# A change to a kernel

A Trainium2 kernel in raw Bass. Each change is traced through the code before it is run; then its result is given, and at the end why.

## The inputs

From the reference program:

~~~python
D_MODEL = 1024
BATCH = 1
SEQ = 512
DEPTH = 1
MEM_LEN = 256
CONV_WIDTH = D_MODEL // 2
CONV_K = 3
ATT_HEADS = 8
HEAD_DIM = 64
ATT_WIDTH = ATT_HEADS * HEAD_DIM
KV_GROUPS = 2
Q_PER_KV = ATT_HEADS // KV_GROUPS
KV_WIDTH = KV_GROUPS * HEAD_DIM
MIX_WIDTH = CONV_WIDTH + ATT_WIDTH
CMP_BLOCK = 32
CMP_STRIDE = 16
CMP_HIDDEN = 256
SLC_BLOCK = 64
N_SELECT = 16
WINDOW = 512
Q_BLOCK = 128
ROPE_THETA = 10000.0
X_HEADS = 4
X_HEAD_DIM = D_MODEL // X_HEADS
D_FF = -(-8 * D_MODEL // (3 * 256)) * 256
EPS = 1e-6
FORCE = 1e4
W_IN_COLS = 3 * CONV_WIDTH + ATT_WIDTH + 6 * KV_WIDTH + 3 * ATT_HEADS
GRID_W = 64
MEM_TOKENS = 256
MLSTM_HEADS = 4
MLSTM_QK_DIM = 64
MLSTM_V_DIM = 128
MLSTM_CHUNK = 64
MLSTM_CONV = 5
NA_HEADS = 8
NA_HEAD_DIM = 32
NA_WIN_ROWS = 8
NA_WIN_COLS = 16
MEM_HEADS = 4
MEM_HEAD_DIM = 64
N_BRANCH = 3
D_FF_2 = 4 * D_MODEL
MLSTM_QK_W = MLSTM_HEADS * MLSTM_QK_DIM
MLSTM_V_W = MLSTM_HEADS * MLSTM_V_DIM
NA_W = NA_HEADS * NA_HEAD_DIM
def setup_inputs(seed=0):
    out = dict(first_inputs(seed))
    for name, value in second_inputs(seed + 1).items():
        if name != "x":
            out[name + "_2"] = value
    return out
def setup_inputs(seed=0):
    import zlib
    import numpy as np
    out = dict(_drawn_inputs(seed))
    spreads = {}
    factors = {'pe_kc': 4.69,
     'conv_b_2': 8.0,
     'b_igate_2': 40.398,
     'g_mlstm_2': 3.849,
     'g_na_q_2': 8.0,
     'g_na_k_2': 8.0,
     'rpb_2': 48.682,
     'g_mem_2': 8.0,
     'g_mem_q_2': 8.0,
     'g_mem_k_2': 8.0}
    for name, (base, spread) in spreads.items():
        noise = np.random.default_rng([zlib.crc32(name.encode()), seed]).standard_normal(out[name].shape)
        drawn = base * np.exp(spread * noise) if base else spread * noise
        out[name] = __import__('jax').numpy.asarray(drawn.astype(out[name].dtype))
    for name, factor in factors.items():
        out[name] = (out[name] * factor).astype(out[name].dtype)
    return out
~~~

## The kernel

This version passes the check below. Parts that the changes do not touch are left out, as marked.

~~~python
from contextlib import ExitStack
import numpy as np
import concourse.bass as bass
from concourse import mybir
F32 = mybir.dt.float32
F32R = mybir.dt.float32r
I32 = mybir.dt.int32
ALU = mybir.AluOpType
ACT = mybir.ActivationFunctionType
X = mybir.AxisListType.X
P = 128
D, S, MEM = 1024, 512, 256
KT, ST, MT = D // P, S // P, MEM // P
EPS = 1e-6
HD = 64
GROUPS, PER_GROUP = 2, 4
CMP, CSTRIDE = 32, 16
NCMP = (S - CMP) // CSTRIDE + 1
CHID = 256
XH, XD = 4, 256
# ... lines 21 to 27 left out
NH, ND = 8, 32
GW = 64
NWIN = 16
ROFF, COFF = 15, 31
LH, LQ, LV = 4, 64, 128
MH, MD = 4, 64
# ... lines 34 to 36 left out
COL = {}
_n = 0
for _name, _rows in VECS:
    COL[_name] = _n
    _n += _rows
NCOL = _n
class Chunk:
    def __init__(self, group, srcs, kts, cols, split=True):
        self.group, self.srcs, self.kts, self.cols, self.split = group, srcs, kts, cols, split
        self.tiles = []
class Group:
    def __init__(self, name, mode, readers):
        self.name, self.mode, self.readers = name, mode, readers
        self.chunks, self.tiles = [], []
class Plan:
    def __init__(self):
# ... lines 53 to 59 stand in the diff
        self.turn += 1
        before = self.bank_owner.get(bank)
# ... lines 62 to 76 left out
    def columns(self, name, w, cols, readers="A"):
        g = self.group(name, "T", readers)
        for c0 in cols:
            c = Chunk(g, [(0, 8, 0, 256, w[:, c0:c0 + 256])], list(range(8)), 256)
            for m in range(2):
                c.tiles.append((self.tile(g), True, True, m, list(range(8))))
            self.chunk(g, c)
    def rows(self, name, w, c0, halves, ntok, readers="A", k0=0, kts=8):
        g = self.group(name, "N", readers)
        for half in range(halves):
            tiles = [self.tile(g) for _ in range(ntok)]
            ks = list(range(kts))
            parts = [ks[i:i + 4] for i in range(0, kts, 4)]
            for i, part in enumerate(parts):
                r0 = (k0 + part[0]) * P
                src = w[r0:r0 + len(part) * P, c0 + 512 * half:c0 + 512 * half + 512]
                c = Chunk(g, [(0, len(part), 0, 512, src)], part, 512)
                for j, n in enumerate(tiles):
                    c.tiles.append((n, i == 0, i == len(parts) - 1, j, part))
                self.chunk(g, c)
def make_plan(a):
    p = Plan()
    w_in = a["w_in"]
    p.rows("q", w_in, 1536, 1, 4)
    p.rows("kv", w_in, 2304, 1, 4)
    p.columns("kcvc", w_in, [2048], readers="V")
    g = p.group("gates", "G", "A")
# ... lines 104 to 112 stand in the diff
        for i in range(2):
            c = Chunk(g, [(0, 8, 0, 256, a["w1_" + name][i * 1024:(i + 1) * 1024, :])], list(range(8)), 256,
                      split=False)
# ... lines 116 to 124 stand in the diff
        g = p.group(f"gu{s}", "T", "A")
# ... lines 126 to 141 left out
    p.rows("memkv", a["w_mem_kv_2"], 0, 1, 2)
    p.rows("v2", w2, 512, 1, 4)
# ... lines 144 to 152 stand in the diff
        c = Chunk(g, [(0, 4, 0, 256, a["w_proj_mlstm_2"][:, cs]), (4, 6, 0, 256, a["w_proj_na_2"][:, cs]),
# ... lines 154 to 162 left out
    rank = 0
# ... lines 164 to 169 left out
class Own:
    def __init__(self, eng, chain):
        self.eng, self.chain, self.count = eng, chain, {}
    def tell(self, ins, sem):
        self.count[sem.name] = self.count.get(sem.name, 0) + 1
        ins.then_inc(sem, 1)
        self.eng.wait_ge(sem, self.count[sem.name])
    def link(self, ins):
        self.tell(ins, self.chain)
def norm_tiles():
    out, base = [], 0
    for phase, ntok, banks, kt0, gain in (
            ("x", ST, 2, 0, COL["norm_mix_pre"]), ("mem", MT, 2, 0, COL["norm_mem"]),
            ("att", ST, 1, 4, COL["norm_attn_out"]), ("hx", ST, 2, 0, COL["norm_x_pre"]),
            ("hf", ST, 2, 0, COL["norm_ffn_pre"]), ("h2", ST, 2, 0, COL["g_mix_2"]),
            ("mem2", MT, 2, 0, COL["g_mem_2"]), ("hm", ST, 1, 0, COL["g_mlstm_2"]),
            ("hna", ST, 1, 4, None), ("h4", ST, 2, 0, COL["g_ffn_2"])):
# ... lines 187 to 190 left out
def program(nc, a, out):
    plan = make_plan(a)
    G = plan.groups
    NT = norm_tiles()
    ntile = {(t[0], t[1]): i for i, t in enumerate(NT)}
    splits = [c for c in plan.chunks if c.split]
    split_rank = {c.n: i + 1 for i, c in enumerate(splits)}
    with ExitStack() as ctx:
        def sb(name, shape, dt=F32):
            return ctx.enter_context(nc.sbuf_tensor(name, shape, dt))
        def sem(name):
            return ctx.enter_context(nc.semaphore(name))
        h = sb("h", [P, ST, D])
        xTh, xTl = sb("xT_high", [P, KT, S], F32R), sb("xT_low", [P, KT, S], F32R)
        raw = sb("raw", [P, RAW, CW])
        wh, wl = sb("w_high", [P, HL, CW], F32R), sb("w_low", [P, HL, CW], F32R)
        stage = sb("stage", [P, 2, D])
        qbuf = sb("qbuf", [P, 2, S])
        junk = sb("junk", [P, D], mybir.dt.bfloat16)
        ident = sb("ident", [P, P])
        ones = sb("ones", [P, P])
        antident = sb("antident", [P, P])
        gcol = sb("gcol", [P, NCOL])
        rms = sb("rms", [P, 64])
        gates = sb("gates", [P, ST, 24])
# ... lines 216 to 219 left out
        eps_col = sb("eps_col", [P, 1])
# ... lines 221 to 225 left out
        def at(name, off, shape, dt=F32):
            size = 4
            for n in shape[1:]:
                size *= n
            assert off + size <= arena_bytes, name
            return nc.alloc_sbuf_tensor_at(name, shape, dt, offset=arena_at + off)
        zT = at("zT", 0, [P, 4, S + 2])
        bgT = at("bgT", 8256, [P, 4, S])
        memTh, memTl = at("memT_high", 0, [P, KT, MEM], F32R), at("memT_low", 8192, [P, KT, MEM], F32R)
        fk, fv = (at("blocks_k", 16448, [P, CMP // 2, GROUPS * NCMP]),
# ... lines 236 to 242 stand in the diff
        ynat = at("ynat", 32832, [P, ST, D])
        qxT = at("qxT", 32832, [P, KT, S])
# ... lines 245 to 251 stand in the diff
        hidk = at("hidk", o, [P, 2, GROUPS * NCMP])
# ... lines 253 to 297 left out
        bank = [ctx.enter_context(nc.psum_tensor(f"bank{i}", [P, S], F32)) for i in range(8)]
        TB, SB = (bank[4], bank[5]), (bank[6], bank[7])
# ... lines 300 to 303 left out
        dense_done, dense_a, dense_v = sem("dense_done"), sem("dense_evac_act"), sem("dense_evac_dve")
        act_chain, dve_chain, pool_chain = sem("act_chain"), sem("dve_chain"), sem("pool_chain")
        x_in, rows_in_s, pe_in_s, pos_in = sem("x_in"), sem("vectors_in"), sem("pe_in_done"), sem("pos_in")
        w2_in, gpost_in, mem_in, mem2_in = sem("w2_in"), sem("gpost_in"), sem("mem_in"), sem("mem2_in")
# ... lines 308 to 311 left out
        q_ready, hi_done, lo_done, h_ready = sem("q_ready"), sem("hi_done"), sem("lo_done"), sem("h_ready")
        vec_tr, vec_col = sem("vec_transposed"), sem("vec_columns")
        qn_in, rot_ready, rot_tr, qkT_ready = sem("qn_in"), sem("rot_ready"), sem("rot_transposed"), sem("qkT_ready")
        rope_ang, rope_sin, rope_ready = sem("rope_angle"), sem("rope_sine"), sem("rope_ready")
        conv_y, conv_sq, conv_ss, conv_rms, conv_q, conv_hi, conv_lo = (
            sem("conv_y"), sem("conv_square"), sem("conv_sum"), sem("conv_rms"), sem("conv_q"),
            sem("conv_hi"), sem("conv_lo"))
# ... lines 319 to 321 left out
        c_scores, c_shift, c_exp, c_tr, c_trin, c_out, c_used = (
            sem("c_scores"), sem("c_shifted"), sem("c_exp"), sem("c_tr"), sem("c_tr_in"), sem("c_out"), sem("c_used"))
        s_done, s_taken, s_max, s_exp, pt_done, pt_a, pt_v, pv_done, o_taken = (
            sem("s_done"), sem("s_taken"), sem("s_max"), sem("s_exp"), sem("pt_done"), sem("pt_act"), sem("pt_dve"),
            sem("pv_done"), sem("o_taken"))
        x_scores, x_max, x_exp, x_norm, x_tr, x_pta, x_ptv, x_out, x_hi, x_lo = (
# ... lines 328 to 334 stand in the diff
            sem("gr_lin"), sem("gr_exp"), sem("gr_ln"), sem("gr_max"), sem("gr_em"), sem("gr_tr"), sem("gr_col"),
# ... lines 336 to 348 left out
        y_q, y_hi, y_lo, out_done = sem("y_q"), sem("y_hi"), sem("y_lo"), sem("out_done")
# ... lines 350 to 356 stand in the diff
            if c.ends:
                eng.wait_ge(dense_done, c.tiles[-1][0] + 1)
            else:
                eng.wait_ge(chunk_used, c.rank)
        def group_used(eng, name):
            used(eng, G[name].chunks[-1])
# ... lines 363 to 368 stand in the diff
            return ap.broadcast_to(shape)
        @block.sync
        def _(sp):
            xv = a["x"].rearrange("(j p) d -> p j d", p=P)
            sp.dma_start(h[:, :, :], xv).then_inc(x_in, 16)
            r = 0
            for name, n in VECS:
# ... lines 376 to 378 left out
                sp.dma_start(rows_in[r:r + n, :], src).then_inc(rows_in_s, 16)
                r += n
            sp.wait_ge(pad_zero, 1)
            for o in (0, 64 + NH * ROFF * COFF):
                sp.dma_start(rpb_pad[0:1, o:o + 64], rpb_zero[0:1, :]).then_inc(pad_in, 16)
            sp.dma_start(rpb_pad[0:1, 64:64 + NH * ROFF * COFF],
                         a["rpb_2"].rearrange("h r c -> (h r c)").rearrange("(o n) -> o n", o=1)).then_inc(pad_in, 16)
            ps = a["positions"]
            sp.wait_ge(const_ready, 1)
            for j in range(ST):
                sp.dma_start(posi[:, j:j + 1], bass.AP(ps.tensor, j * P, [[1, P], [1, 1]])).then_inc(pos_in, 16)
            sp.dma_start(posi[0:NCMP, 4:5], bass.AP(ps.tensor, CMP - 1, [[CSTRIDE, NCMP], [1, 1]]),
                         allow_slow_non_contiguous=True).then_inc(pos_in, 16)
            for i, n in enumerate(("pe_kc", "pe_vc")):
                for g in range(2):
                    sp.dma_start(pe_in[:, i, g, :], a[n]).then_inc(pe_in_s, 16)
# ... lines 395 to 402 stand in the diff
                "proj2_1": lambda: gates_back(0),
                "proj2_2": lambda: gates_back(1),
                "proj2_3": lambda: gates_back(2),
# ... lines 406 to 412 stand in the diff
                    sp.wait_ge(h_ready, after[1])
                sp.dma_start(gpost[:, :], a[name].rearrange("(o d) -> o d", o=1).broadcast_to([P, D]))\
                    .then_inc(gpost_in, 16)
            def second_block_loads():
                sp.wait_ge(h_ready, 12)
                sp.dma_start(mem_nat2[:, :, :], a["mem_2"].rearrange("(j p) d -> p j d", p=P)).then_inc(mem2_in, 16)
# ... lines 419 to 430 left out
            def gates_back(cp):
                if cp == 0:
                    sp.wait_ge(m_out, MH)
                    for e in range(2):
                        sp.wait_ge(spill_out[e], 16 * 12)
                for i in (2 * cp, 2 * cp + 1):
                    if i >= 2:
                        sp.wait_ge(y_q, i - 1)
# ... lines 439 to 479 left out
        def _(pool):
# ... lines 481 to 506 left out
            def low_parts(upto):
                while done[0] < len(splits) and splits[done[0]].n <= upto:
                    c = splits[done[0]]
                    done[0] += 1
                    if c.group.mode == "I":
                        r = (split_rank[c.n] - 1) % HL
                        used(pool, splits[done[0] - 1 - HL])
                        own.link(pool.tensor_copy(wh[:, r, 0:8 * P], bc(small[:, 94:95], [P, 8 * P])))
                        own.tell(pool.tensor_copy(wl[:, r, 0:8 * P], bc(small[:, 94:95], [P, 8 * P])), spread_zero)
# ... lines 516 to 522 stand in the diff
            low_parts(G["if"].chunks[-1].n)
            pool.wait_ge(h_ready, 12)
# ... lines 525 to 583 left out
        def _(act):
            own = Own(act, act_chain)
            done = [0]
            def high(upto):
                while done[0] < len(splits) and splits[done[0]].n <= upto:
                    r = done[0]
                    c = splits[r]
                    done[0] += 1
                    act.wait_ge(raw_in[c.n % RAW], loaded[c.n])
                    if r >= HL:
                        used(act, splits[r - HL])
                    if c.group.mode == "I":
                        act.wait_ge(spread_zero, 1)
                    own.tell(act.copy(split_slot(c, wh), split_slot(c, raw)), wh_done)
            def stat(key, src, width):
                i = STATS.index(key)
                r = rms[:, i:i + 1]
                own.link(act.activation(junk[:, 0:width], src, ACT.Square, accum_out=r))
                own.tell(act.activation(r, r, ACT.Sqrt, bias=eps_col[:, 0:1], scale=1.0 / width), rms_done)
            def hi(i):
                if NT[i][0] in FREE:
                    group_used(act, FREE[NT[i][0]])
                for b in range(NT[i][2]):
                    r = NT[i][3] + b
                    dst, n = turned(i, b, 0)
                    act.wait_ge(q_ready, r + 1)
                    own.tell(act.copy(dst, qbuf[:, r % 2, 0:n * P].rearrange("p (k t) -> p k t", k=n)), hi_done)
            def norm(phase, ntok, width):
                for j in range(ntok):
                    src = SOURCES[phase]
                    stat((phase, j), src[:, j, :], width)
                    if j:
                        hi(ntile[phase, j - 1])
                hi(ntile[phase, ntok - 1])
            def evac(group, write, between=None):
                g = G[group]
                for c in g.chunks:
                    high(c.n + 1)
                    for n, first, last, m, ks in c.tiles:
                        if last and "A" in plan.tiles[n][2]:
                            act.wait_ge(dense_done, n + 1)
                            write(g.tiles.index(n), tile_bank(n))
                    if between:
                        between(c)
# ... lines 628 to 638 left out
            evac("kv", lambda t, src: own.tell(act.copy(kvn[:, t, :], src[:, :]), dense_a))
            evac("kcvc", None)
# ... lines 641 to 649 stand in the diff
                act.activation(hidk[:, m, :], src[:, 0:GROUPS * NCMP], ACT.Silu), dense_a))
            def hidv_out(m, src):
                v = src[:, 0:GROUPS * NCMP].rearrange("p (g j) -> p g j", g=GROUPS)
                for g in range(GROUPS):
# ... lines 654 to 678 stand in the diff
                    act.wait_ge(s_max, s + 1)
                    for br in range(2):
                        own.tell(act.activation(prob[:, s % 2, br, 0:n], prob[:, s % 2, br, 0:n], ACT.Exp,
                                                bias=small[:, 4 * (s % 2) + br:4 * (s % 2) + br + 1],
                                                scale=HD ** -0.5,
                                                accum_out=small[:, 8 + 2 * (s % 4) + br:9 + 2 * (s % 4) + br]), s_exp)
                if s >= 1:
# ... lines 686 to 688 left out
                    if i >= 2:
# ... lines 690 to 695 stand in the diff
                g = G[group]
                last = g.tiles[-4:]
                for c in g.chunks:
                    high(c.n + 1)
                    for n, first, lastc, j, ks in c.tiles:
# ... lines 701 to 703 left out
                        if "A" in plan.tiles[n][2]:
                            act.wait_ge(dense_done, n + 1)
                            own.tell(act.copy(ynat[:, j, 512 * half:512 * half + 512], tile_bank(n)[:, :]), dense_a)
                        if half == 1:
                            if "V" in plan.tiles[n][2]:
                                evacuated(act, n)
# ... lines 710 to 730 stand in the diff
                    act.wait_ge(x_out, 2 * hd + dt + 1)
                    own.tell(act.copy(xTh[:, 2 * hd + dt, :], bank[2 + dt][:, :]), x_hi)
# ... lines 733 to 753 left out
            for s in range(3):
                for c in G[f"gu{s}"].chunks:
                    high(c.n + 1)
                    n = c.tiles[0][0]
                    act.wait_ge(dense_done, n + 1)
# ... lines 759 to 926 left out
        def _(dve):
            own = Own(dve, dve_chain)
            def xn(phase, j, width):
                i = ntile[phase, j]
                k = STATS.index((phase, j))
                dve.wait_ge(rms_done, k + 1)
                own.link(dve.reciprocal(rms[:, k:k + 1], rms[:, k:k + 1]))
                if i >= 2:
                    dve.wait_ge(tr_done, NT[i - 2][3] + NT[i - 2][2])
                own.tell(dve.tensor_scalar(stage[:, i % 2, 0:width], SOURCES[phase][:, j, :], rms[:, k:k + 1], None,
                                           ALU.mult), xn_ready)
            def ql(phase, j):
                i = ntile[phase, j]
                first, gain = NT[i][3], NT[i][5]
                for b in range(NT[i][2]):
                    r = first + b
                    _, n = turned(i, b, 1)
                    dve.wait_ge(tr_done, r + 1)
                    src = TB[r % 2][:, 0:n * P].rearrange("p (k t) -> p k t", k=n)
                    q = qbuf[:, r % 2, 0:n * P].rearrange("p (k t) -> p k t", k=n)
                    if gain is None:
                        own.tell(dve.tensor_copy(q, src), q_ready)
                    else:
                        gv = gcol[:, gain + 4 * b:gain + 4 * b + n]
                        own.tell(dve.tensor_tensor(q, src, bc(gv[:, :, None], [P, n, P]), ALU.mult), q_ready)
                for b in range(NT[i][2]):
                    r = first + b
                    dst, n = turned(i, b, 1)
                    top, _ = turned(i, b, 0)
                    dve.wait_ge(hi_done, r + 1)
                    q = qbuf[:, r % 2, 0:n * P].rearrange("p (k t) -> p k t", k=n)
                    own.tell(dve.tensor_tensor(dst, q, top.bitcast(F32), ALU.subtract), lo_done)
            def norm(phase, ntok, width):
                for j in range(ntok):
                    xn(phase, j, width)
                    if j:
                        ql(phase, j - 1)
                ql(phase, ntok - 1)
            def tile_in(name, t):
                n = G[name].tiles[t]
                dve.wait_ge(dense_done, n + 1)
                return tile_bank(n)
# ... lines 969 to 1027 left out
            for i, f in enumerate((fk, fv)):
                src = tile_in("kcvc", i)
                for g in range(GROUPS):
                    ps = slice(HD * g, HD * g + HD)
                    for odd in range(2):
                        s = src[ps, odd:odd + 1]
                        tokens = bass.AP(s.tensor, s.offset, [[s.ap[0][0], HD], [2, CMP // 2], [CSTRIDE, NCMP]])
                        ins = dve.tensor_tensor(f[HD * odd:HD * odd + HD, :, g * NCMP:(g + 1) * NCMP], tokens,
                                                bc(peT[ps, i, odd::2, None], [HD, CMP // 2, NCMP]), ALU.add)
# ... lines 1037 to 1069 stand in the diff
                ps = slice(32 * hh, 32 * hh + 32)
                own.tell(dve.tensor_copy(vbd[ps, :, hh, :], TB[1][ps, 0:P].rearrange("p (g d) -> p g d", g=GROUPS)),
# ... lines 1072 to 1080 left out
                                       bc(sinT[0:NCMP, 4, None, :].rearrange("p h (a d) -> p h a d", a=2),
                                          [NCMP, GROUPS, 2, 32]), ALU.mult))
# ... lines 1083 to 1088 stand in the diff
                if c:
# ... lines 1090 to 1111 left out
            for s in range(len(ITEMS) + 2):
# ... lines 1113 to 1132 left out
                if s >= 2:
# ... lines 1134 to 1143 left out
                    for br in range(2):
                        ins = dve.scalar_tensor_tensor(out=y, in0=bank[3][:, br * HD:(br + 1) * HD],
# ... lines 1146 to 1151 stand in the diff
                dve.wait_ge(rms_done, k + 1)
                dve.wait_ge(gpost_in, 16 * gains)
                own.link(dve.reciprocal(rms[:, k:k + 1], rms[:, k:k + 1]))
# ... lines 1155 to 1170 stand in the diff
                    c = it % 2
# ... lines 1172 to 1439 left out
        def _(pe):
# ... lines 1441 to 1444 left out
            def turn(phase, j):
                i = ntile[phase, j]
                pe.wait_ge(xn_ready, i + 1)
                for b in range(NT[i][2]):
                    r = NT[i][3] + b
                    if r >= 2:
                        pe.wait_ge(q_ready, r - 1)
                    src = hna[:, j, :] if phase == "hna" else stage[:, i % 2, 512 * b:512 * b + 512]
                    transpose_blocks(TB[r % 2], src, 2 if phase == "hna" else 4).then_inc(tr_done, 1)
# ... lines 1454 to 1457 left out
            def dense(name, xh, xl, ntok=S):
                for c in G[name].chunks:
                    for k in range(len(c.tiles)):
                        product(c, k, xh, xl, ntok)
            def product(c, k_tile, xh, xl, ntok=S, piece=None):
                if True:
# ... lines 1464 to 1476 left out
                    for n, first, last, m, ks in c.tiles[k_tile:k_tile + 1]:
# ... lines 1478 to 1491 left out
                        elif g.mode == "N":
                            for q, k in enumerate(ks):
                                js = slice(m * P, (m + 1) * P)
                                mm = three(ps[:, :], xh[:, k, js], xl[:, k, js], ch[:, q, :], cl[:, q, :],
                                           first and q == 0, last and q == len(ks) - 1)
                        else:
                            for q, k in enumerate(ks):
# ... lines 1499 to 1501 left out
                                mm = three(ps[:, 0:ntok], ch[:, k, cs], cl[:, k, cs], xh[:, k, 0:ntok],
# ... lines 1503 to 1505 left out
                        if last:
# ... lines 1507 to 1512 stand in the diff
            def turned_ready(phase, ntok):
                i = ntile[phase, ntok - 1]
                pe.wait_ge(lo_done, NT[i][3] + NT[i][2])
            def low_all(phase):
                turned_ready(phase, ST if phase not in ("mem", "mem2") else MT)
# ... lines 1518 to 1521 left out
            for i in range(2):
                mm = pe.transpose(SB[1][:, P + CMP * i:P + CMP * (i + 1)], pe_in[:, i, :, :].rearrange(
                    "p g d -> p (g d)"), ident[0:CMP, 0:CMP])
            mm.then_inc(vec_tr, 1)
# ... lines 1526 to 1528 left out
            def turn_rot(r):
                pe.wait_ge(rot_ready, r + 1)
                if r >= 2:
                    pe.wait_ge(qkT_ready, r - 1)
                transpose_blocks(TB[r % 2], qrot[:, r % 2, :], 4 if r < 4 else 2).then_inc(rot_tr, 1)
            dense("q", xTh, xTl)
            dense("kv", xTh, xTl)
            turn_rot(0), turn_rot(1)
# ... lines 1537 to 1560 stand in the diff
                              start=m == 0, stop=m == 1)
            for g in range(GROUPS):
                for m in range(2):
                    mm = pe.matmul(TB[1][:, g * HD:(g + 1) * HD], hidv[:, m, g, :, :].rearrange("p r j -> p (r j)"),
                                   w2v[:, m, :], start=m == 0, stop=m == 1)
            mm.then_inc(cmp_kv, 1)
# ... lines 1567 to 1570 left out
            for c in range(ST):
                if c:
                    pe.wait_ge(c_shift, c)
                for g in range(GROUPS):
                    for t in range(PER_GROUP):
                        ps = slice(HD * g, HD * g + HD)
                        o = t * NCMP
# ... lines 1578 to 1583 stand in the diff
                for g in range(GROUPS):
                    mm = pe.transpose(TB[0][:, g * P:(g + 1) * P],
                                      pc[:, c % 2, 4 * g:4 * g + 4, :].rearrange("p h j -> p (h j)"), ident[:, :])
                mm.then_inc(c_tr, 1)
                pe.wait_ge(c_trin, c + 1)
                if c:
                    pe.wait_ge(c_used, c)
                for g in range(GROUPS):
                    mm = pe.matmul(bank[3][:, g * 256:(g + 1) * 256], pcT[:, g, :],
                                   vbd[:, g, :, :].rearrange("p r d -> p (r d)"), start=True, stop=True)
# ... lines 1594 to 1599 stand in the diff
                    for br in range(2):
                        if s:
                            pe.wait_ge(s_taken, 2 * s - 1 + br)
# ... lines 1603 to 1608 stand in the diff
                    for br, evac_sem in ((0, pt_a), (1, pt_v)):
# ... lines 1610 to 1613 left out
                if s >= 2:
                    i = s - 2
                    qt, g, t = ITEMS[i]
                    pe.wait_ge(pt_a, i + 1)
                    pe.wait_ge(pt_v, i + 1)
                    if i:
                        pe.wait_ge(o_taken, i)
                    for br in range(2):
                        for k in range(qt + 1):
                            mm = pe.matmul(bank[3][:, br * HD:(br + 1) * HD], probT[:, i % 2, br, k, :],
                                           kvn[:, k, 256 * br + P + HD * g:256 * br + P + HD * g + HD],
                                           start=k == 0, stop=k == qt)
                    mm.then_inc(pv_done, 1)
            for j in range(ST):
                turn("att", j)
# ... lines 1629 to 1638 stand in the diff
                evacuated(pe, n)
            for it in range(XH * ST + 2):
                if it < XH * ST:
# ... lines 1642 to 1644 left out
                    for k in range(2):
                        mm = pe.matmul(SB[it % 2][:, 0:MEM], qxT[:, 2 * hd + k, qt * P:(qt + 1) * P],
                                       kxT[:, 2 * hd + k, :], start=k == 0, stop=k == 1)
                    mm.then_inc(x_scores, 1)
                if 1 <= it <= XH * ST:
# ... lines 1650 to 1657 left out
                    mm.then_inc(x_tr, 1)
# ... lines 1659 to 1843 left out
~~~

## The check

Each version is built for the chip and then run in the instruction-level simulator with its race detector on. The run must end, and the outputs must be finite and agree with the reference within bounds. A version can fail by a data race, a semaphore race, a deadlock, NaN or inf, wrong values, a read of memory that it has not written, or a refusal by the build. The simulator fills memory that was never written with NaN and refuses most reads of bytes that still belong to an earlier tile. The race detector takes semaphore waits and drains, with what follows from them, as order. Queue order serves between TensorE's matmuls and transposes, except in the row-tile case below; on another engine it does not order a compute instruction's write after an earlier compute instruction's read, whatever the distance. It also counts as data races, when nothing orders them, two engines on one PSUM bank and 32-partition quadrant, reads included; two matmuls from different row tiles of one tiling mode into one bank and quadrant; and two Pool instructions in which different Q7 cores both read or both write the same 16 partitions, the cores being counted from each operand's start partition. A wait on an engine's compute instruction covers its earlier compute instructions. Most reads of SBUF or PSUM bytes last written under another tensor's name are refused, padding included.

## Change 1, to the kernel above

~~~diff
--- before.py
+++ after.py
@@ -53,7 +53,9 @@
         self.groups, self.chunks, self.tiles = {}, [], []
         self.bank_owner = {}
         self.banks, self.turn = (0, 1, 2, 3), 0
-        self.rank = {"A": 0, "V": 0, "H": 0}
+        self.rank = {"A": 0, "V": 0, "H": 0, "X": 0}
+    def use(self, *banks):
+        self.banks, self.turn = banks, 0
     def tile(self, g):
         n = len(self.tiles)
         bank = self.banks[self.turn % len(self.banks)]
@@ -104,9 +106,6 @@
     c = Chunk(g, [(0, 8, 0, 24, w_in[:, 2816:2840])], list(range(8)), 24)
     c.tiles.append((p.tile(g), True, True, 0, list(range(8))))
     p.chunk(g, c)
-    p.columns("bg", w_in, [0, 256])
-    p.columns("cg", w_in, [512, 768])
-    p.columns("xin", w_in, [1024, 1280], readers="V")
     for name in ("kc", "vc"):
         g = p.group("cmp_" + name, "C", "A")
         tiles = [p.tile(g), p.tile(g)]
@@ -116,9 +115,16 @@
             for m, n in enumerate(tiles):
                 c.tiles.append((n, i == 0, i == 1, m, [8 * i + k for k in range(8)]))
             p.chunk(g, c)
+    p.use(0, 1)
+    p.columns("bg", w_in, [0, 256])
+    p.columns("cg", w_in, [512, 768])
+    p.columns("xin", w_in, [1024, 1280], readers="V")
+    p.columns("kx", a["w_kv_x"], [0, 256, 512, 768])
+    p.use(0, 1, 2, 3)
     p.rows("out", a["w_out"], 0, 2, 4)
-    p.columns("kx", a["w_kv_x"], [0, 256, 512, 768])
-    p.rows("vx", a["w_kv_x"], 1024, 2, 2)
+    p.use(0, 1)
+    p.rows("vx", a["w_kv_x"], 1024, 2, 2, readers="X")
+    p.use(0, 1, 2, 3)
     p.columns("qx", a["w_q_x"], [0, 256, 512, 768])
     p.rows("ox", a["w_o_x"], 0, 2, 4)
     for s, (k0, n) in enumerate(((0, 8), (8, 8), (16, 6))):
@@ -144,9 +150,9 @@
     p.rows("o2", w2, 1024, 1, 4)
     p.rows("naqk", w2, 1552, 1, 4)
     p.rows("navq", w2, 2064, 1, 4)
-    p.banks = (0, 1)
+    p.use(0, 1)
     p.columns("gate2", w2, [2576 + b * D + cp * 256 for cp in range(4) for b in range(3)])
-    p.banks = (0, 1, 2, 3)
+    p.use(0, 1, 2, 3)
     for cp in range(4):
         g = p.group(f"proj2_{cp}", "T", "V")
         cs = slice(cp * 256, cp * 256 + 256)
@@ -236,7 +242,7 @@
                   at("blocks_v", 20448, [P, CMP // 2, GROUPS * NCMP]))
         prob = at("prob", 16448, [P, 2, 2, S])
         probT = at("probT", 24640, [P, 2, 2, ST, P])
-        kxT, vx = at("kxT", 16448, [P, KT, MEM]), at("vx", 24640, [P, MT, D])
+        kxT, vx = at("kxT", 69696, [P, KT, MEM]), at("vx", 24640, [P, MT, D])
         qT = at("qT", 32832, [P, PER_GROUP, S])
         kT = at("kT", 41024, [P, 2, S])
         kvn = at("kvn", 45120, [P, ST, S])
@@ -245,7 +251,7 @@
         yatt = at("yatt", 53312, [P, ST, S])
         qn = at("qn", 53312, [P, 2, S])
         qrot = at("qrot", 57408, [P, 2, S])
-        mem_nat = at("mem_nat", 53312, [P, MT, D])
+        mem_nat = at("mem_nat", 61504, [P, MT, D])
         xprob, xprobT = at("xprob", 53312, [P, 2, MEM]), at("xprobT", 55360, [P, MT, S])
         silu = at("silu", 53312, [P, 2, S])
         o = 61504
@@ -328,7 +334,7 @@
             sem("x_scores"), sem("x_max"), sem("x_exp"), sem("x_norm"), sem("x_tr"), sem("x_pt_act"),
             sem("x_pt_dve"), sem("x_out"), sem("x_hi"), sem("x_lo"))
         hid_q, hid_hi, hid_lo = sem("hid_q"), sem("hid_hi"), sem("hid_lo")
-        spread_zero = sem("spread_zero")
+        spread_zero, vx_taken = sem("spread_zero"), sem("vx_taken")
         n_raw, n_norm, n_tr, n_in, n_copied = sem("n_raw"), sem("n_norm"), sem("n_tr"), sem("n_ready"), sem("n_copied")
         qk_conv, qk_ready = sem("qk_conv"), sem("qk_ready")
         gr_lin, gr_exp, gr_ln, gr_max, gr_em, gr_tr, gr_col, gr_neg = (
@@ -350,7 +356,7 @@
         block = ctx.enter_context(nc.Block())
         def evacuated(eng, n):
             for r, rank in plan.tiles[n][2].items():
-                eng.wait_ge({"A": dense_a, "V": dense_v, "H": hid_q}[r], rank)
+                eng.wait_ge({"A": dense_a, "V": dense_v, "H": hid_q, "X": vx_taken}[r], rank)
         def tile_bank(n):
             return bank[plan.tiles[n][0]]
         def used(eng, c):
@@ -363,6 +369,14 @@
         gate_tiles = [(c, k) for c in G["gate2"].chunks for k in range(2)]
         L_PIECES, A_PIECES = 16, 2
         assert 2 * LH * L_PIECES + NH * ST * A_PIECES == 8 * len(gate_tiles)
+        def pieces(*names):
+            return [(c, k, q) for name in names for c in G[name].chunks for k in range(2) for q in range(8)]
+        early, middle, late = pieces("bg"), pieces("cg", "xin"), pieces("kx")
+        CONV_AT, MEM_AT, KX_AT = 17, 20, 24
+        def cmp_pieces(c):
+            return early[8 * c:8 * c + 8]
+        def item_pieces(s):
+            return middle[4 * s:4 * s + 4] if s < 16 else late[8 * (s - KX_AT):8 * (s - KX_AT) + 8] if s >= KX_AT else []
         def na_piece(s):
             return 2 * LH * L_PIECES + s * A_PIECES
         def bc(ap, shape):
@@ -395,8 +409,8 @@
             for t, n in ((w2k, "w2_kc"), (w2v, "w2_vc")):
                 sp.dma_start(t[:, :, :], a[n].rearrange("(m p) d -> p m d", p=P)).then_inc(w2_in, 16)
             before = {
-                "cmp_kc": lambda: late_mem(),
-                "kx": lambda: post_gain("norm_mix_post", None),
+                "kx": lambda: late_mem(),
+                "out": lambda: post_gain("norm_mix_post", None),
                 "ox": lambda: post_gain("norm_x_post", ("h", 4)),
                 "gu2": lambda: post_gain("norm_ffn_post", ("h", 8)),
                 "qk2": lambda: second_block_loads(),
@@ -406,7 +420,7 @@
                 "out2": lambda: gates_back(3),
             }
             def late_mem():
-                sp.wait_ge(qkT_ready, 8)
+                sp.wait_ge(c_used, ST)
                 sp.dma_start(mem_nat[:, :, :], a["mem"].rearrange("(j p) d -> p j d", p=P)).then_inc(mem_in, 16)
             def post_gain(name, after):
                 if after:
@@ -516,7 +530,7 @@
                     pool.wait_ge(wh_done, split_rank[c.n])
                     own.tell(pool.tensor_tensor(split_slot(c, wl), split_slot(c, raw), split_slot(c, wh).bitcast(F32),
                                                 ALU.subtract), wl_done)
-            low_parts(G["xin"].chunks[-1].n)
+            low_parts(G["gates"].chunks[-1].n)
             pool.wait_ge(qkT_ready, 8)
             own.link(pool.memset(vbd[:, :, :, :], 0.0))
             own.tell(pool.memset(hidv[:, :, :, :, :], 0.0), hid_zero)
@@ -641,9 +655,6 @@
             evac("gates", lambda t, src: own.tell(
                 act.activation(gates[:, :, :], src[:, 0:4 * 24].rearrange("p (j c) -> p j c", j=4), ACT.Sigmoid),
                 dense_a))
-            evac("bg", lambda t, src: own.tell(act.copy(bgT[:, t, :], src[:, :]), dense_a))
-            evac("cg", lambda t, src: own.tell(act.copy(zT[:, t, 2:S + 2], src[:, :]), dense_a))
-            evac("xin", None)
             act.wait_ge(qkT_ready, 8)
             act.wait_ge(hid_zero, 1)
             evac("cmp_kc", lambda m, src: own.tell(
@@ -654,25 +665,36 @@
                     ins = act.activation(hidv[:, m, g, :, 0:NCMP], bc(v[:, g, None, :], [P, 4, NCMP]), ACT.Silu)
                     own.tell(ins, dense_a) if g == GROUPS - 1 else own.link(ins)
             evac("cmp_vc", hidv_out)
-            for ct in range(4):
+            copy_out = {"bg": lambda t, src: act.copy(bgT[:, t, :], src[:, :]),
+                        "cg": lambda t, src: act.copy(zT[:, t, 2:S + 2], src[:, :]),
+                        "kx": lambda t, src: act.copy(kxT[:, t, :], src[:, 0:MEM])}
+            def pieces_out(ps):
+                for c, k, q in ps:
+                    if k == q == 0:
+                        high(c.n + 1)
+                    if q == 7 and c.group.name in copy_out:
+                        n = c.tiles[k][0]
+                        act.wait_ge(dense_done, n + 1)
+                        own.tell(copy_out[c.group.name](c.group.tiles.index(n), tile_bank(n)), dense_a)
+            def conv_square(ct):
                 act.wait_ge(conv_y, ct + 1)
                 own.tell(act.activation(stage[:, ct // 2, (ct % 2) * S:(ct % 2) * S + S], bgT[:, ct, :], ACT.Square),
                          conv_sq)
-            act.wait_ge(conv_ss, 1)
-            own.tell(act.activation(stage[:, 0, 0:S], SB[1][:, :], ACT.Sqrt, bias=eps_col[:, 0:1],
-                                    scale=1.0 / 512), conv_rms)
-            group_used(act, "xin")
-            for ct in range(4):
-                act.wait_ge(conv_q, ct + 1)
-                own.tell(act.copy(xTh[:, ct, :], qbuf[:, ct % 2, :]), conv_hi)
-            act.wait_ge(mem_in, 16)
-            act.wait_ge(conv_lo, 4)
-            norm("mem", MT, D)
+            def conv_root():
+                act.wait_ge(conv_ss, 1)
+                own.tell(act.activation(stage[:, 0, 0:S], bank[2][:, :], ACT.Sqrt, bias=eps_col[:, 0:1],
+                                        scale=1.0 / 512), conv_rms)
+            def conv_high():
+                group_used(act, "xin")
+                for ct in range(4):
+                    act.wait_ge(conv_q, ct + 1)
+                    own.tell(act.copy(xTh[:, ct, :], qbuf[:, ct % 2, :]), conv_hi)
             for c in range(ST):
                 act.wait_ge(c_shift, c + 1)
                 if c >= 2:
                     act.wait_ge(c_tr, c - 1)
                 own.tell(act.activation(pc[:, c % 2, :, 0:NCMP], scb[:, :, :], ACT.Exp, scale=HD ** -0.5), c_exp)
+                pieces_out(cmp_pieces(c))
             for s in range(len(ITEMS) + 1):
                 if s < len(ITEMS):
                     n = (ITEMS[s][0] + 1) * P
@@ -690,6 +712,20 @@
                         act.wait_ge(pv_done, i - 1)
                     own.tell(act.copy(probT[:, i % 2, 0, 0:k, :],
                                       TB[0][:, 0:k * P].rearrange("p (k q) -> p k q", k=k)), pt_a)
+                pieces_out(item_pieces(s))
+                if s >= 10 and s % 2 == 0 and s < 18:
+                    conv_square((s - 10) // 2)
+                if s == CONV_AT:
+                    conv_root()
+                if s == CONV_AT + 1:
+                    conv_high()
+                if s == MEM_AT:
+                    act.wait_ge(mem_in, 16)
+                    stat(("mem", 0), mem_nat[:, 0, :], D)
+                    stat(("mem", 1), mem_nat[:, 1, :], D)
+                if s == MEM_AT + 2:
+                    hi(ntile["mem", 0])
+                    hi(ntile["mem", 1])
             act.wait_ge(o_taken, len(ITEMS))
             norm("att", ST, 512)
             def post(group, yname, hname, src_ready, filler=None):
@@ -710,21 +746,21 @@
                             stat((yname, j), ynat[:, j, :], D)
                             act.wait_ge(h_ready, src_ready + j + 1)
                             stat((hname, j), h[:, j, :], D)
-                            if j and not filler:
+                            if filler:
+                                filler(j)
+                            if j:
                                 hi(ntile[hname, j - 1])
-                if filler:
-                    filler()
-                else:
-                    hi(ntile[hname, 3])
-            def fill_kv():
-                evac("kx", lambda t, src: own.tell(act.copy(kxT[:, t, :], src[:, 0:MEM]), dense_a))
-                hi(ntile["hx", 0])
-                hi(ntile["hx", 1])
-                evac("vx", lambda t, src: own.tell(
-                    act.copy(vx[:, t % 2, 512 * (t // 2):512 * (t // 2) + 512], src[:, :]), dense_a))
-                hi(ntile["hx", 2])
-                hi(ntile["hx", 3])
-            post("out", "yo", "hx", 0, fill_kv)
+                hi(ntile[hname, 3])
+            def vx_out(j):
+                g = G["vx"]
+                high(g.chunks[j].n + 1)
+                if j % 2:
+                    for t in (j - 1, j):
+                        n = g.tiles[t]
+                        act.wait_ge(dense_done, n + 1)
+                        own.tell(act.copy(vx[:, t % 2, 512 * (t // 2):512 * (t // 2) + 512], tile_bank(n)[:, :]),
+                                 vx_taken)
+            post("out", "yo", "hx", 0, vx_out)
             evac("qx", lambda t, src: own.tell(act.copy(qxT[:, t, :], src[:, :]), dense_a))
             def x_high(hd):
                 for dt in range(2):
@@ -1037,33 +1073,6 @@
                         own.tell(ins, dense_v) if g == odd == 1 else own.link(ins)
             rot_copy(2), rot_copy(3), rope_k(0), rope_k(1), rot_copy(4), rot_copy(5), rope_k(2), rope_k(3)
             rot_copy(6), rot_copy(7)
-            for ct in range(4):
-                src = tile_in("xin", ct)
-                evacuated(dve, G["cg"].tiles[ct])
-                own.tell(dve.tensor_tensor(zT[:, ct, 2:S + 2], zT[:, ct, 2:S + 2], src[:, :], ALU.mult), dense_v)
-            for ct in range(4):
-                w = lambda k: gcol[:, COL["conv_w"] + 4 * k + ct:COL["conv_w"] + 4 * k + ct + 1]
-                own.link(dve.tensor_scalar(qbuf[:, 0, :], zT[:, ct, 0:S], w(0), None, ALU.mult))
-                for k in (1, 2):
-                    own.link(dve.scalar_tensor_tensor(out=qbuf[:, 0, :], in0=zT[:, ct, k:S + k], scalar=w(k),
-                                                      in1=qbuf[:, 0, :], op0=ALU.mult, op1=ALU.add))
-                evacuated(dve, G["bg"].tiles[ct])
-                own.tell(dve.tensor_tensor(bgT[:, ct, :], qbuf[:, 0, :], bgT[:, ct, :], ALU.mult), conv_y)
-            dve.wait_ge(conv_rms, 1)
-            inv = stage[:, 0, 0:S]
-            own.link(dve.reciprocal(inv, inv))
-            def conv_scale(ct):
-                g = gcol[:, COL["norm_conv_out"] + ct:COL["norm_conv_out"] + ct + 1]
-                own.tell(dve.scalar_tensor_tensor(out=qbuf[:, ct % 2, :], in0=bgT[:, ct, :], scalar=g, in1=inv,
-                                                  op0=ALU.mult, op1=ALU.mult), conv_q)
-            conv_scale(0)
-            for ct in range(4):
-                if ct < 3:
-                    conv_scale(ct + 1)
-                dve.wait_ge(conv_hi, ct + 1)
-                own.tell(dve.tensor_tensor(xTl[:, ct, :], qbuf[:, ct % 2, :], xTh[:, ct, :].bitcast(F32),
-                                           ALU.subtract), conv_lo)
-            norm("mem", MT, D)
             dve.wait_ge(cmp_kv, 1)
             own.link(dve.tensor_copy(kcn[0:NCMP, :], TB[0][0:NCMP, 0:P]))
             for hh in range(4):
@@ -1083,6 +1092,32 @@
             kc_add(dve.tensor_tensor, v2(krp), v2(krs))
             dve.wait_ge(kc_tr, 1)
             own.tell(dve.tensor_copy(kcT[:, 0:NCMP], TB[0][:, 0:NCMP]), kcT_ready)
+            def conv(ct):
+                src = tile_in("xin", ct)
+                evacuated(dve, G["cg"].tiles[ct])
+                own.tell(dve.tensor_tensor(zT[:, ct, 2:S + 2], zT[:, ct, 2:S + 2], src[:, :], ALU.mult), dense_v)
+                w = lambda k: gcol[:, COL["conv_w"] + 4 * k + ct:COL["conv_w"] + 4 * k + ct + 1]
+                own.link(dve.tensor_scalar(qbuf[:, 0, :], zT[:, ct, 0:S], w(0), None, ALU.mult))
+                for k in (1, 2):
+                    own.link(dve.scalar_tensor_tensor(out=qbuf[:, 0, :], in0=zT[:, ct, k:S + k], scalar=w(k),
+                                                      in1=qbuf[:, 0, :], op0=ALU.mult, op1=ALU.add))
+                evacuated(dve, G["bg"].tiles[ct])
+                own.tell(dve.tensor_tensor(bgT[:, ct, :], qbuf[:, 0, :], bgT[:, ct, :], ALU.mult), conv_y)
+            def conv_norm():
+                dve.wait_ge(conv_rms, 1)
+                inv = stage[:, 0, 0:S]
+                own.link(dve.reciprocal(inv, inv))
+                def scaled(ct):
+                    g = gcol[:, COL["norm_conv_out"] + ct:COL["norm_conv_out"] + ct + 1]
+                    own.tell(dve.scalar_tensor_tensor(out=qbuf[:, ct % 2, :], in0=bgT[:, ct, :], scalar=g, in1=inv,
+                                                      op0=ALU.mult, op1=ALU.mult), conv_q)
+                scaled(0)
+                for ct in range(4):
+                    if ct < 3:
+                        scaled(ct + 1)
+                    dve.wait_ge(conv_hi, ct + 1)
+                    own.tell(dve.tensor_tensor(xTl[:, ct, :], qbuf[:, ct % 2, :], xTh[:, ct, :].bitcast(F32),
+                                               ALU.subtract), conv_lo)
             evacuated(dve, G["gates"].tiles[0])
             for c in range(ST):
                 dve.wait_ge(c_scores, 2 * c + 2)
@@ -1146,6 +1181,16 @@
                                                        scalar=small[:, 48 + br:49 + br], in1=y,
                                                        op0=ALU.mult, op1=ALU.add)
                         own.tell(ins, o_taken) if br else own.link(ins)
+                if s >= 9 and s % 2 and s < 17:
+                    conv((s - 9) // 2)
+                if s == CONV_AT + 1:
+                    conv_norm()
+                if s == MEM_AT + 1:
+                    xn("mem", 0, D)
+                    xn("mem", 1, D)
+                if s == MEM_AT + 2:
+                    ql("mem", 0)
+                    ql("mem", 1)
             norm("att", ST, 512)
             def post(yname, j, gains):
                 k = STATS.index((yname, j))
@@ -1155,16 +1200,11 @@
                 own.link(dve.scalar_tensor_tensor(out=ynat[:, j, :], in0=ynat[:, j, :], scalar=rms[:, k:k + 1],
                                                   in1=gpost[:, :], op0=ALU.mult, op1=ALU.mult))
                 own.tell(dve.tensor_tensor(h[:, j, :], h[:, j, :], ynat[:, j, :], ALU.add), h_ready)
-            for j in range(2):
+            for j in range(ST):
                 post("yo", j, 1)
+                if j:
+                    ql("hx", j - 1)
                 xn("hx", j, D)
-            post("yo", 2, 1)
-            post("yo", 3, 1)
-            ql("hx", 0)
-            xn("hx", 2, D)
-            ql("hx", 1)
-            xn("hx", 3, D)
-            ql("hx", 2)
             ql("hx", 3)
             def attention(scores, mx, exp_, normed, tr, pts, outs, prob_, probT_, scale, items, final):
                 for it in range(items):
@@ -1507,6 +1547,12 @@
                             mm.then_inc(dense_done, 1)
                         elif k_tile == len(c.tiles) - 1:
                             mm.then_inc(chunk_used, 1)
+            def x_pieces(ps):
+                for c, k, q in ps:
+                    if c.group.name == "kx":
+                        product(c, k, memTh, memTl, MEM, piece=q)
+                    else:
+                        product(c, k, xTh, xTl, piece=q)
             def gate_pieces(u0, n):
                 for u in range(u0, u0 + n):
                     product(*gate_tiles[u // 8], xTh, xTl, piece=u % 8)
@@ -1537,24 +1583,15 @@
             dense("kcvc", xTh, xTl)
             turn_rot(2), turn_rot(3)
             dense("gates", xTh, xTl)
-            dense("bg", xTh, xTl)
             turn_rot(4), turn_rot(5)
-            dense("cg", xTh, xTl)
-            turn_rot(6), turn_rot(7)
-            dense("xin", xTh, xTl)
             for i, (name, f) in enumerate((("cmp_kc", fk), ("cmp_vc", fv))):
                 evacuated(pe, G["kcvc"].tiles[i])
                 dense(name, f, None)
-            for ct in range(4):
-                pe.wait_ge(conv_sq, ct + 1)
-                mm = pe.matmul(SB[1][:, :], ones[:, :], stage[:, ct // 2, (ct % 2) * S:(ct % 2) * S + S],
-                               start=ct == 0, stop=ct == 3)
-            mm.then_inc(conv_ss, 1)
-            for j in range(MT):
-                turn("mem", j)
+                if i == 0:
+                    turn_rot(6), turn_rot(7)
             pe.wait_ge(w2_in, 32)
             evacuated(pe, G["cmp_vc"].tiles[1])
-            low_all("mem")
+            pe.wait_ge(qkT_ready, 8)
             for g in range(GROUPS):
                 for m in range(2):
                     pe.matmul(TB[0][0:NCMP, g * HD:(g + 1) * HD], hidk[:, m, g * NCMP:(g + 1) * NCMP], w2k[:, m, :],
@@ -1578,6 +1615,7 @@
                         mm = pe.matmul(SB[g][:, o:o + NCMP], qT[ps, t, c * P:(c + 1) * P], kcT[ps, 0:NCMP],
                                        start=True, stop=True)
                     mm.then_inc(c_scores, 1)
+                x_pieces(cmp_pieces(c))
                 pe.wait_ge(c_exp, c + 1)
                 if c:
                     pe.wait_ge(c_trin, c)
@@ -1594,6 +1632,18 @@
                 mm.then_inc(c_out, 1)
             pe.wait_ge(c_used, ST)
             for s in range(len(ITEMS) + 2):
+                if s == CONV_AT:
+                    for ct in range(4):
+                        pe.wait_ge(conv_sq, ct + 1)
+                        mm = pe.matmul(bank[2][:, :], ones[:, :], stage[:, ct // 2, (ct % 2) * S:(ct % 2) * S + S],
+                                       start=ct == 0, stop=ct == 3)
+                    mm.then_inc(conv_ss, 1)
+                if s == MEM_AT + 3:
+                    pe.wait_ge(pt_a, s - 1)
+                    pe.wait_ge(pt_v, s - 1)
+                    turn("mem", 0)
+                    turn("mem", 1)
+                    pe.wait_ge(q_ready, NT[ntile["mem", 1]][3] + 2)
                 if s < len(ITEMS):
                     qt, g, t = ITEMS[s]
                     ps = slice(HD * g, HD * g + HD)
@@ -1603,6 +1653,9 @@
                         n = (qt + 1) * P
                         pe.matmul(SB[br][:, 0:n], qT[ps, t, qt * P:(qt + 1) * P], kT[ps, br, 0:n],
                                   start=True, stop=True).then_inc(s_done, 1)
+                    if s == KX_AT:
+                        low_all("mem")
+                    x_pieces(item_pieces(s))
                 if 1 <= s <= len(ITEMS):
                     i = s - 1
                     k = ITEMS[i][0] + 1
@@ -1629,10 +1682,12 @@
             low_all("att")
             pe.wait_ge(conv_lo, 4)
             dense("out", xTh, xTl)
-            dense("kx", memTh, memTl, MEM)
-            turn("hx", 0), turn("hx", 1)
-            dense("vx", memTh, memTl)
-            turn("hx", 2), turn("hx", 3)
+            for i, c in enumerate(G["vx"].chunks):
+                for k in range(2):
+                    product(c, k, memTh, memTl)
+                if i:
+                    turn("hx", i - 1)
+            turn("hx", 3)
             low_all("hx")
             dense("qx", xTh, xTl)
             for n in G["qx"].tiles[-4:] + G["vx"].tiles[-4:]:
~~~

### Trace

**Step 1. Hunks in order.**
- Plan: rank key "X" and `use()`, which resets `turn`. Groups bg, cg, xin and kx move after cmp_vc on banks 0 and 1. Out goes on 0-3 from turn 0, vx on 0 and 1 with reader "X", and gate2 and proj2 now restart at turn 0.
- Arena: `kxT` 16448 to 69696, `mem_nat` 53312 to 61504. New semaphore `vx_taken`.
- Piece lists: bg over the four `c` trips, cg and xin over s=0..15, kx from s=24.
- SP: mem load at kx after `c_used` 4; first gpost load at out.
- Pool: the first `low_parts` stops at gates.
- ACT: conv, mem norm and kx copies go inside the loops; vx goes inside `post`.
- DVE: conv at s=9,11,13,15, `conv_norm` at 18, mem at 21 and 22; the hx order changes.
- PE: conv sum in `bank[2]` at 17, mem turns at 23, pieces interleaved, vx interleaved with hx turns.

**Step 2. Tile order and ranks.** `dense_done` waits use n+1, so PE must finish tiles in plan order: q, kv, kcvc, gates, cmp_kc, cmp_vc, bg, cg, xin, kx, out, vx. PE's code has that order. ACT bumps `dense_a` for q, kv, gates, cmp, bg, cg, kx, out; the first two vx copies fall between out copies, and they bump `vx_taken` instead. DVE bumps `dense_v` for kcvc, then xin in `conv(ct)`. All three counts agree with the plan.

**Step 3. Banks.** From q the turns give kcvc 0,1; gates 2; cmp_kc 3,0; cmp_vc 1,2. Is `bank[2]` free for the conv sum at s=17? Its last tile is cmp_vc tile 1, and PE has executed `evacuated(pe, G["cmp_vc"].tiles[1])`. That `dense_a` rank covers cmp_kc's bank 3 as well, before `c_out` writes it. ACT reads bank 2 in `conv_root`; out's writes there follow `pe.wait_ge(conv_lo, 4)`, which follows `conv_rms`.

**Step 4. PE before `cmp_kv`.** `low_all("mem")` is gone; it covered TB. The last users of TB are rotations 6 and 7, and `pe.wait_ge(qkT_ready, 8)` covers both. ACT waits for `qkT_ready` 8 before evacuating cmp_kc. Could that hang? PE turns 6 and 7 after cmp_kc's matmuls, and cmp_kc's banks 3 and 0 need only kv and kcvc evacuated. The rotations do not need ACT's cmp copy, so there is no cycle. Pool's memset also needs only `qkT_ready`, after which it runs `low_parts` through the later groups.

**Step 5. The `c` loop.** `early` has 2*2*8 = 32 pieces, 8 per trip. bg chunk 0's high part is made by `high(c.n + 1)` at cmp_vc's last chunk. At c=0 PE issues scores, 8 pieces, then waits `c_exp`; ACT does the exp first and then waits for bg tile 0. bg chunk 1 is split at ACT c=0 and needed by PE at c=2. At c=3 tile 3 ends. No cycle. HL is in unshown lines; with two or more slots, each `used` names a chunk PE has already passed.

**Step 6. The item loop, cg and xin.** `middle` has 64 pieces, 4 per s. cg tile 0 ends at s=1, cg tile 3 at s=7, xin tile 0 at s=9, tile 3 at s=15. `conv(0)` runs at DVE s=9, `conv(3)` at s=15, each after its tile. xin tile 2 reuses bank 0 at s=12, after `conv(0)`'s `dense_v`. ACT squares at 10, 12, 14, 16; PE sums at 17; ACT roots at 17; DVE scales at 18 while ACT's `conv_high` runs at 18. ACT overwrites `xTh` only after `group_used(act, "xin")`, and kx reads `memTh`. `scaled(2)` reuses qbuf 0 after `conv_hi` 1.

**Step 7. Mem norm.** ACT stats at s=20, DVE `xn` at 21, `ql` at 22, PE turns at the top of 23. Does DVE block PE? PE needs `pt_a` and `pt_v` of 22, meaning i=21, done in trip 22 before the mem work. `pv_done` for i=20 is issued at PE s=22. `turn("mem",0)` uses r=8,9 and old `q_ready` counts 7,8; r=10 needs count 9 from `ql("mem",0)`. Its low part needs ACT's `hi`, next in ACT's order. PE then waits `q_ready` 12, which releases TB for item 22. This closes.

**Step 8. Overlays.** `memTh` (0..8192) and `memTl` (8192..16384) lie over `zT` and `bgT`. ACT's `hi` waits `q_ready`, which DVE raises after its conv reads; ACT's square reads precede `conv_rms`, which DVE waited on. Stage's PE reads precede `conv_ss`. `mem_nat` ends 61504+8192 = 69696, where `kxT` begins, ending 77888; yatt ends 61504, so it is clear. `xprobT` reaches 63552, after mem_nat's last reads. What else lives from 61504 on, and `arena_bytes`, are in lines left out. The mem load waits `c_used` 4, after PE's last reads of the compression operands; later users of that range cannot be read.

**Step 9. kx.** 64 pieces at 8 per s run s=24..31; `low_all("mem")` precedes them. ACT's s=32 slice is empty. Loads wait `c_used`, met before s=0, while ACT first needs kx0 at s=12. PE reads `kxT` after qx's `dense_a` ranks, which include kx.

**Step 10. `post("out")` with vx.** vx tiles use banks 0,1; their former owners are out tiles 4,5, copied at ACT j=0,1. At j=1 ACT waits for vx tiles 0,1 (chunk 1); PE turns hx 0 next, and DVE's `xn("hx",0)` does not wait on ACT's j=1. Then `hi(0)` releases `ql("hx",0)`, and `xn("hx",1)` feeds the turn after chunk 2. Chunk 2 reuses the banks after `vx_taken` 2. At j=2, `post("yo",2)` comes before `ql("hx",1)`, so `h_ready` 3 arrives. At j=3 ACT waits for chunk 3, issued after turn hx 1, and hx 2 follows. No cycle. `vx` over `probT` follows `o_taken` 32; PE's reads of `vx` wait on rank "X".

**Step 11. Legality and later banks.** Copies read PSUM on ACT, writing SBUF, which the Trainium skill allows. The conv sum is 512 fp32, one bank. Pieces accumulate in their own banks, so no other group's start flag clears their bits; the skill limits clearing to the bank and quadrants written. The turn reset shifts later bank numbers; printed later waits go by tile, some are unshown.

**Step 12. Weighing.** No printed line yields a fault. The riskiest access is the mem turn into TB amid the items, closed by the `pt_a`/`pt_v` waits and `q_ready` 12. The residual risk is the unshown arena contents and the shifted banks in the second block. The forecast is a pass.

Verdict before the run: it passes the check (chance of passing: 73 in 100).

### Result

The version passed the check.

## Why change 1 passed

A near version failed with a data race:

~~~text
PsumBankConflict: PSUM bank conflict (core 0): PE WRITE(bank1) and the earlier Activation READ(bank1) both use PSUM bank 1, partitions 0-31, and nothing orders them: the earlier instruction is Activation instruction #220 and engine PE is only synchronized with Activation instructions through #216.
Prior Instruction I-2045 : ACT TensorCopy wait:S[dense_done]>=42 out=[dt.float32@ynat_62_set+2560:[[4096, 128], [1, 512]]] in=[dt.float32@bank1_set:[[512, 128], [1, 512]]]  update:S[dense_evac_act]++1
[cut]
~~~

From that version to this one (the hunks that bear on the fault; one other is left out):

~~~diff
--- before.py
+++ after.py
@@ -54,5 +54,7 @@
         self.bank_owner = {}
         self.banks, self.turn = (0, 1, 2, 3), 0
-        self.rank = {"A": 0, "V": 0, "H": 0}
+        self.rank = {"A": 0, "V": 0, "H": 0, "X": 0}
+    def use(self, *banks):
+        self.banks, self.turn = banks, 0
     def tile(self, g):
         n = len(self.tiles)
@@ -114,12 +116,14 @@
                 c.tiles.append((n, i == 0, i == 1, m, [8 * i + k for k in range(8)]))
             p.chunk(g, c)
-    p.banks = (0, 1)
+    p.use(0, 1)
     p.columns("bg", w_in, [0, 256])
     p.columns("cg", w_in, [512, 768])
     p.columns("xin", w_in, [1024, 1280], readers="V")
     p.columns("kx", a["w_kv_x"], [0, 256, 512, 768])
-    p.banks = (0, 1, 2, 3)
+    p.use(0, 1, 2, 3)
     p.rows("out", a["w_out"], 0, 2, 4)
-    p.rows("vx", a["w_kv_x"], 1024, 2, 2)
+    p.use(0, 1)
+    p.rows("vx", a["w_kv_x"], 1024, 2, 2, readers="X")
+    p.use(0, 1, 2, 3)
     p.columns("qx", a["w_q_x"], [0, 256, 512, 768])
     p.rows("ox", a["w_o_x"], 0, 2, 4)
@@ -331,5 +335,5 @@
             sem("x_pt_dve"), sem("x_out"), sem("x_hi"), sem("x_lo"))
         hid_q, hid_hi, hid_lo = sem("hid_q"), sem("hid_hi"), sem("hid_lo")
-        spread_zero = sem("spread_zero")
+        spread_zero, vx_taken = sem("spread_zero"), sem("vx_taken")
         n_raw, n_norm, n_tr, n_in, n_copied = sem("n_raw"), sem("n_norm"), sem("n_tr"), sem("n_ready"), sem("n_copied")
         qk_conv, qk_ready = sem("qk_conv"), sem("qk_ready")
@@ -353,5 +357,5 @@
         def evacuated(eng, n):
             for r, rank in plan.tiles[n][2].items():
-                eng.wait_ge({"A": dense_a, "V": dense_v, "H": hid_q}[r], rank)
+                eng.wait_ge({"A": dense_a, "V": dense_v, "H": hid_q, "X": vx_taken}[r], rank)
         def tile_bank(n):
             return bank[plan.tiles[n][0]]
@@ -756,5 +760,5 @@
                         act.wait_ge(dense_done, n + 1)
                         own.tell(act.copy(vx[:, t % 2, 512 * (t // 2):512 * (t // 2) + 512], tile_bank(n)[:, :]),
-                                 dense_a)
+                                 vx_taken)
             post("out", "yo", "hx", 0, vx_out)
             evac("qx", lambda t, src: own.tell(act.copy(qxT[:, t, :], src[:, :]), dense_a))
~~~

The easiest break is in `post("out", …)`: `vx_out` copies vx tiles 0 and 1 after out tile 5 but before out tile 6, while the plan ranks all eight out tiles first. The passing version keeps that right by counting vx apart, in `vx_taken`, through `readers="X"`.

In the near version those copies bumped `dense_a`. With R counted before out, tile 6's rank is R+7. ACT's `dense_a` increments come in the order out 0 to 5, vx 0, vx 1, out 6, so vx 0 met R+7 two increments early. The blamed read fits: `ynat` offset 2560 is j=2, half 1, and `dense_done` 42 is tile 41, out tile 6.

The near plan kept `turn` running: 41 % 4 puts out 6 in bank 1, and 45 % 4 puts vx 2 there. The PE write is therefore likely vx 2; the cut message does not name it. The deciding rule comes from the code: a counting semaphore proves a rank only if increments follow rank order. The PSUM page gives the bank rule.

The bank resets matter too. Out 4 and 5 now own vx's banks. On the near banks with honest counts, vx 3 would wait for out 7 (ACT j=3), while ACT at j=2 waits in `hi` for hx 1, which PE turns later: likely a deadlock (not run).

On a chip. No chip run of this version is shown, and a pass in the simulator leaves that open.

The trace in hindsight. The forecast was right. Step 2 decided it: vx copies "fall between out copies, and they bump `vx_taken` instead"; step 10 adds the owners, out tiles 4 and 5. Neither spelled out the early-met rank.

Step 8 is false at "`xprobT` reaches 63552": [P, 2, 512] fp32 is 4096 bytes, so 55360 + 4096 = 59456, below `mem_nat` at 61504.

Steps 5 (HL), 8 (what else lives from 61504, `arena_bytes`) and 11 (later waits) rested partly on left-out lines. The pass settles those doubts for the simulator, as it does the waits of steps 7 and 10.

To carry over. When evacuations of two matmul groups are interleaved on one engine, compare the order of semaphore increments with the order in which ranks were assigned. Also recompute which earlier tile owns each bank, and when that tile is read.
